# A change to a kernel

A Trainium2 kernel in Tile. Each change is traced through the code before it is run; then its result is given, and at the end why.

## The inputs

From the reference program:

~~~python
D_MODEL = 1024
BATCH = 1
SEQ = 1024
DEPTH = 1
MEM_LEN = 256
EXPAND = 2
D_MIX = EXPAND * D_MODEL
GLA_HEADS = 4
GLA_HEAD_K = 128
GLA_HEAD_V = 256
GLA_KEY_WIDTH = GLA_HEADS * GLA_HEAD_K
GLA_VAL_WIDTH = GLA_HEADS * GLA_HEAD_V
GLA_LOWRANK = 16
GLA_GATE_TAU = 16.0
HGRN_HEADS = 4
HGRN_HEAD_DIM = 128
HGRN_WIDTH = HGRN_HEADS * HGRN_HEAD_DIM
LB_FLOOR = 1e-30
XATTN_HEADS = 4
XATTN_HEAD_DIM = 128
XATTN_WIDTH = XATTN_HEADS * XATTN_HEAD_DIM
SPLIT_SIZES = (GLA_KEY_WIDTH, GLA_KEY_WIDTH, GLA_VAL_WIDTH, GLA_LOWRANK,
               HGRN_WIDTH, HGRN_WIDTH, HGRN_WIDTH,
               XATTN_WIDTH,
               D_MIX)
D_IN_PROJ = 6160
CHUNK = 16
NORM_EPS = 1e-6
kernel_name = "hybrid_gla_hgrn2_memxattn_parallel_heads"
_drawn_inputs = setup_inputs
def setup_inputs(seed: int = 0) -> dict:
    key = jax.random.key(seed)
    ks = jax.random.split(key, 14)
    f32 = jnp.float32
    nrm = lambda k, shape, scale: (jax.random.normal(k, shape, f32) * scale).astype(f32)
    return {
        "x": nrm(ks[0], (BATCH, SEQ, D_MODEL), 1.0),
        "mem": nrm(ks[1], (BATCH, MEM_LEN, D_MODEL), 1.0),
        "norm_w": 1.0 + nrm(ks[2], (DEPTH, D_MODEL), 0.1),
        "w_in": nrm(ks[3], (DEPTH, D_MODEL, D_IN_PROJ), D_MODEL ** -0.5),
        "gla_w_gate_up": nrm(ks[4], (DEPTH, GLA_LOWRANK, GLA_KEY_WIDTH), GLA_LOWRANK ** -0.5),
        "gla_b_gate": nrm(ks[5], (DEPTH, GLA_KEY_WIDTH), 0.1),
        "gla_norm_w": 1.0 + nrm(ks[6], (DEPTH, GLA_HEAD_V), 0.1),
        "hgrn_lower_bounds": nrm(ks[7], (DEPTH, HGRN_WIDTH), 0.5),
        "hgrn_norm_w": 1.0 + nrm(ks[8], (DEPTH, HGRN_HEAD_DIM), 0.1),
        "mem_norm_w": 1.0 + nrm(ks[9], (DEPTH, D_MODEL), 0.1),
        "w_mem_kv": nrm(ks[10], (DEPTH, D_MODEL, 2 * XATTN_WIDTH), D_MODEL ** -0.5),
        "xattn_norm_w": 1.0 + nrm(ks[11], (DEPTH, XATTN_HEAD_DIM), 0.1),
        "w_out": nrm(ks[12], (DEPTH, D_MIX, D_MODEL), D_MIX ** -0.5),
        "final_norm_w": 1.0 + nrm(ks[13], (D_MODEL,), 0.1),
    }
def setup_inputs(seed=0):
    import zlib
    import numpy as np
    out = dict(_drawn_inputs(seed))
    spreads = {}
    factors = {'gla_b_gate': 3.395}
    for name, (base, spread) in spreads.items():
        noise = np.random.default_rng([zlib.crc32(name.encode()), seed]).standard_normal(out[name].shape)
        drawn = base * np.exp(spread * noise) if base else spread * noise
        out[name] = __import__('jax').numpy.asarray(drawn.astype(out[name].dtype))
    for name, factor in factors.items():
        out[name] = (out[name] * factor).astype(out[name].dtype)
    return out
~~~

## The kernel

This version passes the check below. Parts that the changes do not touch are left out, as marked.

~~~python
from contextlib import ExitStack
import concourse.bass as bass
import concourse.tile as tile
from concourse import mybir
from concourse.masks import make_identity
F32 = mybir.dt.float32
F32R = mybir.dt.float32r
BF16 = mybir.dt.bfloat16
I32 = mybir.dt.int32
U32 = mybir.dt.uint32
U8 = mybir.dt.uint8
AF = mybir.ActivationFunctionType
ALU = mybir.AluOpType
AX = mybir.AxisListType
PSUM = bass.MemoryType.PSUM
P = 128
S = 1024
D = 1024
M = 256
KT = D // P
NB = S // P
HALF = S // 2
RANK = 16
EPS = 1e-6
AUX = 1536
QSCALE = 128 ** -0.5
LB_FLOOR = 1e-30
TAU = 16.0
WCOL = 1024
EARLY = 8
LO_ON_DVE = (0, 1, 4)
# ... lines 32 to 34 left out
DECAY_MIN_G = 2.0 ** -40
# ... lines 36 to 38 left out
GQ, GK, GV, GLR, HQ, HF, HI, XQ, GATE = 0, 512, 1024, 2048, 2064, 2576, 3088, 3600, 4112
V_NW, V_MNW, V_B, V_LB, V_GN, V_HN, V_XN = 0, 8, 16, 20, 24, 26, 27
# ... lines 41 to 43 left out
    kind, n = group
# ... lines 45 to 52 left out
    for kind, n in GROUPS:
# ... lines 54 to 71 left out
class Trunk:
    def __init__(self, tc, ctx, args, robust):
# ... lines 74 to 76 left out
        self.cp = ctx.enter_context(tc.tile_pool(name=tag + "c", bufs=1))
        self.sp = ctx.enter_context(tc.tile_pool(name=tag + "s", bufs=2))
        self.pp = ctx.enter_context(tc.tile_pool(name=tag + "pp", bufs=3, space=PSUM))
# ... lines 80 to 84 left out
        self.bg, self.tail = [], []
        self.sg_bufs = 2 if robust else 4
        self.o_bufs = 4 if robust else 5
    def t(self, tag, shape, dtype=F32, bufs=None):
        return self.sp.tile(shape, dtype, tag=tag, name=tag, **({"bufs": bufs} if bufs else {}))
    def c(self, name, shape, dtype=F32):
        return self.cp.tile(shape, dtype, tag=name, name=name)
    def ps(self, tag, shape):
        pool = self.pp if tag == "pp" else self.pa
        return pool.tile(shape, F32, tag=tag, name=tag)
# ... lines 95 to 110 left out
        hi = self.t("whi", [P, WCOL], F32R, bufs=3)
        lo = self.t("wlo", [P, WCOL], F32R, bufs=3)
        nc.scalar.copy(hi[:, :n], st[:, :n])
        eng = nc.vector if i in LO_ON_DVE else nc.gpsimd
# ... lines 115 to 140 left out
        hi, lo, n = self.ready.pop(i)
# ... lines 142 to 147 left out
    def split(self, to, x, eng):
        self.nc.scalar.copy(to[0], x)
        eng.tensor_tensor(to[1], x, to[0].bitcast(F32), op=ALU.subtract)
    def mm3(self, out, lhs, rhs, first, last):
        mm = self.nc.tensor.matmul
        mm(out, lhs[0], rhs[0], start=first, stop=False)
        mm(out, lhs[0], rhs[1], start=False, stop=False)
        mm(out, lhs[1], rhs[0], start=False, stop=last)
# ... lines 156 to 161 left out
        for _ in range(3):
# ... lines 163 to 178 left out
        nc.scalar.activation(out, tmp, AF.Exp, scale=-0.5)
# ... lines 180 to 183 left out
    def factors(self, sm, col, n):
        nc = self.nc
        acc = self.ps("pp", [P, HALF])
        for b in range(n):
            nc.tensor.matmul(acc[:, b : b + 1], sm[:, b * P : (b + 1) * P], self.ones[:, :1], start=True, stop=True)
        self.rsqrt_act(col[:, :n], acc[:, :n], col[:, 4 : 4 + n])
    def spread(self, ps, col, n):
        nc = self.nc
        diag = self.t("h", [P, HALF], bufs=2)
        for b in range(n):
            nc.vector.tensor_scalar(diag[:, b * P : (b + 1) * P], self.ident, col[:, b : b + 1], None, op0=ALU.mult)
        nc.tensor.matmul(ps, self.ones, diag[:, : n * P], start=True, stop=True)
    def warm(self, n):
        ps = self.ps("pp", [P, HALF])
        for _ in range(n):
# ... lines 199 to 201 left out
        self.ident = self.c("ident", [P, P])
        self.ones = self.c("ones", [P, P])
        self.glr = [self.c(f"glr{i}", [P, 96], F32R) for i in range(2)]
        self.vec = self.c("vec", [P, NVEC])
        self.small = self.c("small", [P, 16])
        self.eps = self.c("eps", [P, 1])
        self.tiny = {k: self.c("tiny" + k, [P, 64]) for k in "GH"}
        self.memT = [self.t("qk", [P, 4, M], bufs=4) for _ in range(2)]
# ... lines 210 to 277 left out
        gt = self.t("aux", [P, AUX], bufs=1)[:, :P]
# ... lines 279 to 291 left out
    def load_x(self, h, i):
        ks, sl = slice(4 * i, 4 * i + 4), slice(h * HALF, (h + 1) * HALF)
        self.nc.sync.dma_start(self.acc[:, ks, sl], self.a["xT"][:, ks, sl])
    def norm_x(self, h):
        nc = self.nc
        sl = slice(h * HALF, (h + 1) * HALF)
        sm = self.t("g", [P, HALF], bufs=2)
# ... lines 299 to 305 left out
        self.sm = sm
    def norm_x_factors(self):
        self.col = self.t("rs_r", [P, 8])
# ... lines 309 to 311 left out
        sl = slice(h * HALF, (h + 1) * HALF)
# ... lines 313 to 316 left out
        rb = self.ps("sc", [P, HALF])
# ... lines 318 to 328 left out
        mhi = [self.t("mh", [P, 2, M], F32R, bufs=4) for _ in range(4)]
        mlo = [self.t("ml", [P, 2, M], F32R, bufs=4) for _ in range(4)]
        hi = lambda k: mhi[k // 2][:, k % 2]
        lo = lambda k: mlo[k // 2][:, k % 2]
        sm = self.t("h", [P, M], bufs=2)
        rb = self.t("o", [P, M], bufs=self.o_bufs)
        col = self.c("col", [P, 8])
# ... lines 336 to 347 left out
        def scales():
            ps = self.ps("sc", [P, M])
            self.factors(sm, col, 2)
            self.spread(ps, col, 2)
            nc.scalar.copy(rb, ps)
        self.mk = self.t("v", [P, 8, M], bufs=1)
        self.mv = self.mk[:, 4:8].rearrange("p (a b) m -> p a (b m)", a=2)
        def key(i):
            def f():
                whi, wlo = self.w_next()
                if i % 2 == 0:
                    held.append(self.ps("tr" if i else "oT", [P, 2, M]))
                ps = held[i // 2][:, i % 2]
                for k in range(KT):
                    self.mm3(ps, (whi[:, k], wlo[:, k]), (hi(k), lo(k)), k == 0, k == KT - 1)
            return f
        accs, held = [], []
# ... lines 365 to 391 left out
        def part(h, q):
            def f():
                if h == 0 and q == 0:
                    st["w"] = self.w_next()
                if q == 0:
                    st["ps"] = self.ps("pp", [P, HALF])
                whi, wlo = st["w"]
                sl = slice(h * HALF, (h + 1) * HALF)
                for k in range(4 * q, 4 * q + 4):
                    w = (whi[k], wlo[k]) if isinstance(whi, list) else (whi[:, k], wlo[:, k])
                    self.mm3(
                        st["ps"], w, (self.hhi[:, k, sl], self.hlo[k // 2][:, k % 2, sl]), k == 0, k == KT - 1
                    )
                if q == 1:
                    evac(st["ps"], h)
            return f
# ... lines 408 to 416 left out
                ps = self.ps("pp", [P, HALF])
# ... lines 418 to 453 left out
        tr = self.ps("tr", [P, 512])
# ... lines 455 to 463 left out
                ps = self.ps("pp", [P, HALF])
# ... lines 465 to 492 left out
        sl = slice(h * HALF, (h + 1) * HALF)
        view = lambda x: x.rearrange("p (c h t) -> p c h t", h=2, t=64)
        gb, qb, kb = view(g["g"][s][h]), view(g["EQ"][s][:, sl]), view(g["EK"][s][:, sl])
        if h == 0:
            g.setdefault("T", {})[s] = self.t("T", [P, 2, NB], bufs=4)
        tt = g["T"][s][:, :, 4 * h : 4 * h + 4]
        tiny = self.tiny[g["kind"]]
# ... lines 500 to 522 left out
        kb = k.rearrange("p (c h t) -> p c h t", h=2, t=64)
        r = self.t("rng", [P, 4])
        nc.vector.tensor_reduce(r[:, 0:1], kb[:, :, 0], axis=AX.XY, op=ALU.max, apply_absolute_value=True)
        nc.vector.tensor_reduce(r[:, 1:2], g["T"][s], axis=AX.XY, op=ALU.min)
# ... lines 527 to 532 left out
        sc = [self.t(f"scr{s}", [P, 4, P], bufs=2) for _ in range(2)]
        tt = self.t("T", [P, 2, NB], bufs=4)
# ... lines 535 to 573 left out
                    ps = self.ps("sc", [P, 512])
# ... lines 575 to 594 left out
        first = []
# ... lines 596 to 628 left out
        first, second = [], []
# ... lines 630 to 670 left out
                    nc.vector.tensor_tensor(g["Q"][s][:, sl], ps, g["Q"][s][:, sl], op=ALU.mult)
# ... lines 672 to 687 left out
        cs = slice(c * P, (c + 1) * P)
        if g["kind"] == "X":
            g.setdefault("p", {})[c] = p = [self.t(n, [P, M], bufs=2) for n in ("kT", "S")]
            sc = self.ps("sc", [P, 2, M])
# ... lines 692 to 701 left out
                nc.tensor.matmul(sc[:, s], g["Q"][s][:, cs], self.mk[:, 2 * g["n"] + s], start=True, stop=True)
# ... lines 703 to 713 left out
            sc = self.ps("sc", [P, 2, P])
# ... lines 715 to 736 left out
            tr = self.ps("tr", [P, 2, P])
# ... lines 738 to 746 left out
    def step_T(self, g, c):
        if g["kind"] != "X":
            return
        nc = self.nc
        p = g["p"].pop(c)
        pT = [self.t("Y", [P, 2, P], bufs=2) for _ in range(2)]
        tr = self.ps("tr", [P, 2, 2, P])
        for s in range(2):
            for m in range(2):
                nc.tensor.transpose(tr[:, s, m], p[s][:, m * P : (m + 1) * P], self.ident)
        for s in range(2):
            nc.vector.tensor_copy(pT[s], tr[:, s])
        g.setdefault("pT", {})[c] = pT
    def by_parts(self, g):
        return g["kind"] == "G" and not self.robust
    def step_B(self, g, c):
        nc = self.nc
        cs = slice(c * P, (c + 1) * P)
        nh = 1 if g["kind"] == "G" else 2
# ... lines 766 to 773 left out
        else:
# ... lines 775 to 785 left out
                    nc.tensor.matmul(o[:, s], g["Q"][s][:, cs], g["S"][:, s], start=False, stop=True)
            if c < NB - 1:
                kT = g["kT"].pop(c)
                kv = self.ps("kv", [P, nh, w])
# ... lines 790 to 797 left out
                for s in range(nh):
                    T = g["T"][s]
                    T1, T2 = T[:, 0, c + 1 : c + 2], T[:, 1, c : c + 1]
# ... lines 801 to 810 left out
                        nc.vector.tensor_scalar(Y[:, s], g["S"][:, s], T2, None, op0=ALU.mult)
# ... lines 812 to 816 left out
        if c % 4 == 0:
            g["ss"] = self.t("ss", [P, 4, nh])
            g["o"] = {}
        osb = self.t("o", [P, nh, w], bufs=self.o_bufs)
        junk = self.t("junk", [P, 256], BF16, bufs=1)
        for s in range(nh):
            nc.scalar.activation(
                junk[:, s * w : (s + 1) * w], o[:, s], AF.Square, accum_out=g["ss"][:, c % 4, s : s + 1]
            )
        nc.vector.tensor_copy(osb, o)
# ... lines 827 to 832 stand in the diff
        w = 256 // nh
        n = 4 * nh
        os, ss, sums = g["o"], g["ss"], g["sum"][half] if g["kind"] == "X" else None
        sg = g["sg"]
        def norm():
            a = self.t("rs_a", [P, 8])
            r = self.t("rs_r", [P, 8])
            sv = ss.rearrange("p b h -> p (b h)")
            if g["kind"] == "X":
# ... lines 842 to 849 left out
            if g.get("last") and half:
# ... lines 851 to 854 left out
            if g["kind"] == "X":
                nc.vector.tensor_tensor(r, r, iv, op=ALU.mult)
# ... lines 857 to 863 stand in the diff
                for b in range(4):
                    ob = os[b].rearrange("p h w -> p (h w)")
                    nc.tensor.transpose(oT[:, b * P : (b + 1) * P], ob[:, e * P : (e + 1) * P], self.ident)
                col = {"G": V_GN + e, "H": V_HN, "X": V_XN}[g["kind"]]
                lo = self.t("ml", [P, HALF], F32R, bufs=4)
                hi = self.t("mh", [P, HALF], F32R, bufs=4)
                x = self.t("h", [P, HALF], bufs=2)
                nc.vector.scalar_tensor_tensor(
                    x, oT, self.vec[:, col : col + 1], sg[e, half], op0=ALU.mult, op1=ALU.mult
                )
                nc.scalar.copy(hi, x)
                eng = nc.vector if g.get("last") and half else nc.gpsimd
# ... lines 876 to 879 left out
    def gate_units(self, g):
        nc = self.nc
        g["sg"] = {}
        parts = []
        for e in range(2):
            def evac(ps, h, e=e):
                t = self.t("sg", [P, HALF], bufs=self.sg_bufs)
                nc.scalar.activation(t, ps, AF.Silu)
                g["sg"][e, h] = t
            parts.append(self.proj(evac))
        a, b = parts
        return a[:2] + b[:2], a[2:] + b[2:]
# ... lines 892 to 895 left out
            def f():
                if not st:
                    st[0], st[1] = self.w_next(), self.w_next()
                whi, wlo = st[h]
                ps = self.ps("pp", [P, HALF])[:, : c1 - c0]
                for e in range(2):
                    hi, lo = g["m"][e, b // 4]
                    sl = slice((b % 4) * P, (b % 4 + 1) * P)
                    self.mm3(ps, (hi[:, sl], lo[:, sl]), (whi[:, e, c0:c1], wlo[:, e, c0:c1]), e == 0, e == 1)
                dst = self.acc[:, b, h * HALF + c0 : h * HALF + c1]
                nc.vector.tensor_tensor(dst, dst, ps, op=ALU.add)
# ... lines 907 to 911 left out
        def square(b, i):
            def f():
                c0, c1 = cuts(b)[i : i + 2]
                if i == 0 and (b % 2 == 0 or b >= solo):
                    fin[b] = self.t("fss", [P, 2, 3])
                ss = fin[b][:, 0] if b in fin else fin[b - 1][:, 1]
                junk = self.t("sg", [P, HALF], bufs=self.sg_bufs)
                nc.scalar.activation(
                    junk[:, : c1 - c0], self.acc[:, b, c0:c1], AF.Square, accum_out=ss[:, i : i + 1]
                )
            return f
# ... lines 923 to 957 left out
    def run(self):
# ... lines 959 to 961 left out
        mem = self.memory()
# ... lines 963 to 970 left out
        def second_half():
            self.norm_x_apply(1)
            for i in range(2):
                nc.sync.dma_start(self.acc[:, 4 * i : 4 * i + 4], self.a["x"][:, 4 * i : 4 * i + 4])
# ... lines 975 to 1045 left out
        last = self.out_units(groups[-1], True)
# ... lines 1047 to 1052 left out
    def verdict(self):
# ... lines 1054 to 1056 left out
        ps = self.ps("pp", [P, HALF])
        nc.tensor.matmul(ps[:1, :NFLAG], self.ones[:, :1], self.gd, start=True, stop=True)
        nc.vector.tensor_reduce(cnt[:, 0:1], ps[:1, :NFLAG], axis=AX.X, op=ALU.add)
# ... lines 1060 to 1062 left out
LAYOUT = PLAN + [("v", GV, 256, 0, 4), ("v", GV, 256, 4, 4), ("glr",)]
SCRATCH = 512
NSLOT = 5
# ... lines 1066 to 1071 stand in the diff
        self.dp = ctx.enter_context(tc.tile_pool(name="fd", bufs=1, space=DRAM))
        self.ops, self.loads, self.raws = [], [], {}
        self.n_prep = self.n_load = self.live = 0
        self.slots = {}
    def load(self, entry, j):
        self.loads.append((entry, j))
        return len(self.loads) - 1
# ... lines 1079 to 1090 stand in the diff
            self.issue(self.n_load)
    def prepare(self, i):
        nc = self.nc
        raw, need, sub, free, make = self.ops[i]
        while self.n_load <= need:
            self.issue(self.n_load)
        if sub:
            d, a, b = (self.raws[j] for j in sub)
            nc.vector.tensor_tensor(d, a, b, op=ALU.subtract)
        if make:
            self.slots[i] = make(self.raws[raw])
        else:
            hi = self.t("whi", [P, HALF], F32R, bufs=NSLOT)
# ... lines 1104 to 1111 stand in the diff
        self.n_prep = i + 1
        self.live += 1
    def w(self, i, k):
        while self.n_prep <= i:
# ... lines 1116 to 1123 stand in the diff
        self.live -= 1
    def a_tile(self, dtype=F32R):
# ... lines 1126 to 1133 stand in the diff
        self.ones = self.c("ones", [P, P])
        self.vec = self.c("vec", [P, NVEC])
        self.small = self.c("small", [P, 16])
# ... lines 1137 to 1161 stand in the diff
        self.gcol = 0
        self.scm = [self.c(f"scm{i}", [P, 2, P]) for i in range(2)]
        mf = self.t("h", [P, P], bufs=2)
        nc.vector.memset(mf, 1.0)
        nc.gpsimd.affine_select(
            mf, mf, pattern=[[1, P]], compare_op=ALU.is_ge, fill=0.0, base=0, channel_multiplier=-1
# ... lines 1168 to 1183 left out
    def norm_x(self, h):
        nc = self.nc
        sm = self.t("acc", [P, HALF], bufs=3)
        for k in range(KT):
            if k == 0:
                nc.scalar.square(sm, self.x[h][0])
            else:
                sq = self.t("sg", [P, HALF], bufs=self.sg_bufs)
                nc.scalar.square(sq, self.x[h][k])
                nc.vector.tensor_tensor(sm, sm, sq, op=ALU.add)
        self.sm = sm
    def halves(self, name, x, eng):
# ... lines 1196 to 1255 stand in the diff
        def key(i):
            def f():
# ... lines 1258 to 1292 stand in the diff
        mm(out, lhs[0], rhs[1], start=False, stop=False, skip_group_check=skip)
        mm(out, lhs[1], rhs[0], start=False, stop=last, skip_group_check=skip)
    def pair(self, c1, c2, ev):
        nc, add = self.nc, self.add
        b11, b12 = self.load(("in", c1), 0), self.load(("in", c2), 0)
        b22, b21 = self.load(("in", c2), 1), self.load(("in", c1), 1)
        base = add(b11)
        add(b11, b12, (b11, b12, b11))
# ... lines 1301 to 1325 left out
        def part(p, q):
            def f():
                if p == 0 and q == 0:
                    st["ps"] = [self.ps("pp", [P, HALF]) for _ in range(3)]
                if q == 0:
                    st["w"] = self.w(base + p, 4)
                whi, wlo = st["w"]
                name, bank = prods[p]
                for k in (2 * q, 2 * q + 1):
                    self.mm3(
                        st["ps"][bank],
                        (whi[:, k], wlo[:, k]),
                        self.A[name][k],
# ... lines 1339 to 1341 left out
                    )
                if q == 1:
                    self.w_done(base + p)
# ... lines 1345 to 1350 stand in the diff
        c, d = (self.load(("v", col, 256, 4, 4), j) for j in range(2))
        base = add(a)
        add(b)
# ... lines 1354 to 1358 left out
        def part(p, j):
            def f():
                if p == 0 and j == 0:
                    g["v"] = self.t("v", [P, NB, 256], bufs=1)
                    st["ps"] = [self.ps(t, [P, 2, 256]) for t in ("o", "kv", "sc", "tr")]
                whi, wlo = self.w(base + p, 2)
                name = ("A11" if j < 2 else "S1") if p < 2 else "A12" if p < 4 else "A22"
                for i in range(2):
                    sl = slice((2 * j + i) % 4 * P, ((2 * j + i) % 4 + 1) * P)
                    for k in range(2):
                        hi, lo = self.A[name][2 * (p % 2) + k]
                        first, last = p == 0 and i == k == 0, (p == 3 or p == 5) and i == k == 1
# ... lines 1371 to 1396 left out
        base = self.add(r, make=pack(0))
        self.add(r, make=pack(1))
        self.add(r, free=(r,), make=pack(2))
# ... lines 1400 to 1403 left out
                ps = self.ps("pp", [P, HALF])
# ... lines 1405 to 1431 left out
    def gates_gla(self, g, n):
        nc = self.nc
        def part(h):
            def f():
# ... lines 1436 to 1444 left out
                ps = self.ps("pp", [P, HALF])
                sl = slice(h * HALF, (h + 1) * HALF)
                nc.tensor.matmul(ps, self.wup[:, n * P : (n + 1) * P], self.glrT[:, sl], start=True, stop=True)
                bias = self.vec[:, V_B + n : V_B + n + 1]
                gt = g["EQ"][0][:, sl]
                a = self.t("h", [P, HALF], bufs=2)
                nc.scalar.activation(a, ps, AF.Abs, bias=bias)
                nc.scalar.activation(gt, ps, AF.Relu, bias=self.nbias[:, n : n + 1], scale=-1.0)
                with self.tc.issue_after(g["set"]):
# ... lines 1454 to 1463 stand in the diff
        qb, kb = view(g["EQ"][s][:, h * HALF : (h + 1) * HALF]), view(ek)
        if s not in g.setdefault("T", {}):
            g["T"][s] = self.t("T", [P, 2, NB], bufs=4)
        tt = g["T"][s][:, :, 4 * h : 4 * h + 4]
        tiny = self.tiny[g["kind"]]
        def scans():
            nc.vector.memset(kb[:, :, 0, 63:64], 1.0)
            for c in range(4):
                nc.vector.tensor_tensor_scan(qb[:, c, 1], qb[:, c, 1], tiny, 1.0, op0=ALU.mult, op1=ALU.max)
                nc.vector.tensor_tensor_scan(
                    kb[:, c, 0, 0:63][:, ::-1],
                    qb[:, c, 0, 1:64][:, ::-1],
                    tiny[:, :63],
                    1.0,
                    op0=ALU.mult,
                    op1=ALU.max,
                )
            nc.vector.tensor_tensor(tt[:, 0], kb[:, :, 0, 0], qb[:, :, 0, 0], op=ALU.mult)
            nc.vector.tensor_copy(tt[:, 1], qb[:, :, 1, 63])
        return [
            scans,
            lambda: nc.vector.reciprocal(qb[:, :, 0], kb[:, :, 0]),
            lambda: nc.vector.reciprocal(kb[:, :, 1], qb[:, :, 1]),
        ]
    def plus(self, out, ps, u):
        self.nc.vector.tensor_tensor(out, ps, u, op=ALU.add)
    def summed(self, ps, u):
        if u is None:
            return ps
# ... lines 1493 to 1499 stand in the diff
            for i in range(2):
                if g["Q"][i] is None:
                    g["Q"][i] = self.t("qk", [P, S], bufs=4)
            out = g["Q"][e][:, h * HALF : (h + 1) * HALF]
            if u is None:
# ... lines 1505 to 1511 stand in the diff
        c = GATE + P * etiles((g["kind"], g["n"]))
        def ev(e, h, ps, u):
            t = g["sg"][e, h] = self.t("sg", [P, HALF], bufs=self.sg_bufs)
            if u is not None:
                self.plus(t, ps, u)
            nc.scalar.activation(t, ps if u is None else t, AF.Silu)
        return self.pair(c, c + P, ev)
    def qk_units(self, g, n):
        nc = self.nc
        done = []
        def ev(e, h, ps, u):
            t = (g["Q"], g["K"])[e][0][:, h * HALF : (h + 1) * HALF]
            nc.vector.tensor_tensor(t, self.summed(ps, u), t, op=ALU.mult)
            done.append(e)
            if e == 1 and done.count(1) == 2:
                self.check_range(g, 0, g["K"][0])
        return self.pair(GQ + P * n, GK + P * n, ev)
    def hq_units(self, g, n):
        nc = self.nc
        def ev(e, h, ps, u):
            t = g["Q"][e][:, h * HALF : (h + 1) * HALF]
            nc.vector.tensor_tensor(t, self.summed(ps, u), t, op=ALU.mult)
        return self.pair(HQ + P * 2 * n, HQ + P * (2 * n + 1), ev)
    def hf_units(self, g, n):
# ... lines 1536 to 1538 left out
        def ev(s, h, ps, u):
# ... lines 1540 to 1545 left out
            col = 2 * n + s
            lm, lr = self.lb_max[:, col : col + 1], self.lb_rest[:, col : col + 1]
            sl = slice(h * HALF, (h + 1) * HALF)
            gt, k, ek = g["EQ"][s][:, sl], g["K"][s][:, sl], g["EK"][:, (j % 2) * HALF : (j % 2 + 1) * HALF]
# ... lines 1550 to 1558 left out
            self.bg += self.decays(g, s, h, ek) + [keys]
        return self.pair(HF + P * 2 * n, HF + P * (2 * n + 1), ev)
    def split_q(self, g, c):
        if not hasattr(self, "qs"):
            t = self.t("wup", [P, HALF], F32R, bufs=1).rearrange("p (i s t) -> p i s t", i=2, s=2)
            self.qs = t[:, 0], t[:, 1]
# ... lines 1565 to 1570 stand in the diff
        nc = self.nc
        e0 = etiles((g["kind"], g["n"]))
        base = len(self.ops)
        for h in range(2):
            for j in range(2):
                r = self.load(("out", e0, h), j)
                self.add(r, free=(r,))
# ... lines 1578 to 1588 left out
        def unit(n, c0=0, c1=HALF):
            h, b = order[n]
            def f():
# ... lines 1592 to 1594 left out
                ps = self.ps("pp", [P, HALF])[:, : c1 - c0]
                for e in range(2):
                    hi, lo = g["m"][e, b // 4]
# ... lines 1598 to 1614 left out
        def square(b, i):
            def f():
                c0, c1 = cuts(b)[i : i + 2]
                if i == 0 and (b % 2 == 0 or b >= solo):
                    fin[b] = self.t("fss", [P, 2, 3])
                ss = fin[b][:, 0] if b in fin else fin[b - 1][:, 1]
                junk = self.t("sg", [P, HALF], bufs=self.sg_bufs)
                h = c0 // HALF
                x = acc[h, b][:, c0 - h * HALF : c1 - h * HALF]
                nc.scalar.activation(junk[:, : c1 - c0], x, AF.Square, accum_out=ss[:, i : i + 1])
            return f
# ... lines 1626 to 1661 left out
    def loop(self, g, fill):
# ... lines 1663 to 1670 left out
        for c in range(NB):
# ... lines 1672 to 1678 left out
            if pend and c > 3:
                pend.pop(0)()
            self.background()
        self.tail = self.step_C(g, 1)
    def run(self):
# ... lines 1684 to 1703 stand in the diff
            if i >= 1:
                if i >= 2:
                    n, kind = g["n"], g["kind"]
                    if kind == "G":
                        u = self.glr_units() if n == 0 else []
                        u += self.gates_gla(g, n) + self.v_units(g, GV + 256 * n)
                        u += self.gate_units(g) + self.qk_units(g, n)
                    else:
                        u = self.hf_units(g, n) + self.v_units(g, HI + 256 * n)
                        u += self.gate_units(g) + self.hq_units(g, n)
                    first.append(u)
# ... lines 1715 to 1733 stand in the diff
                self.background()
            self.loop(g, fill[i])
        for i, f in enumerate(last):
            f()
            if self.tail and (i == 0 or i >= 6):
                self.tail.pop(0)()
        assert self.gcol == NFLAG and self.n_prep == len(self.ops), (self.gcol, self.n_prep, len(self.ops))
# ... lines 1741 to 1812 left out
~~~

## The check

Each version is built for the chip and then run in the instruction-level simulator with its race detector on. The run must end, and the outputs must be finite and agree with the reference within bounds. A version can fail by a data race, a semaphore race, a deadlock, NaN or inf, wrong values, a read of memory that it has not written, or a refusal by the build. The simulator fills memory that was never written with NaN and refuses most reads of bytes that still belong to an earlier tile. Tile gives a tile its slot at its first write; tiles of one tag take their slots in the order in which the code first writes them, while other ready work may be reordered; a deadlock over slots is found when the kernel is built. The race detector takes semaphore waits and drains, with what follows from them, as order. Queue order serves between TensorE's matmuls and transposes, except in the row-tile case below; on another engine it does not order a compute instruction's write after an earlier compute instruction's read, whatever the distance. It also counts as data races, when nothing orders them, two engines on one PSUM bank and 32-partition quadrant, reads included; two matmuls from different row tiles of one tiling mode into one bank and quadrant; and two Pool instructions in which different Q7 cores both read or both write the same 16 partitions, the cores being counted from each operand's start partition. A wait on an engine's compute instruction covers its earlier compute instructions. Most reads of SBUF or PSUM bytes last written under another tensor's name are refused, padding included.

## Change 1, to the kernel above

~~~diff
--- before.py
+++ after.py
@@ -827,6 +827,8 @@
         g["o"][c % 4] = osb
     def eps_of(self, g):
         return EPS
+    def scale_o(self, x, r):
+        self.nc.vector.tensor_scalar(x, x, r, None, op0=ALU.mult)
     def step_C(self, g, half):
         nc = self.nc
         nh = 1 if g["kind"] == "G" else 2
@@ -857,7 +859,7 @@
             for b in range(4):
                 for s in range(nh):
                     i = b * nh + s
-                    nc.vector.tensor_scalar(os[b][:, s], os[b][:, s], r[:, i : i + 1], None, op0=ALU.mult)
+                    self.scale_o(os[b][:, s], r[:, i : i + 1])
         def gate(e):
             def f():
                 oT = self.ps("oT", [P, HALF])
@@ -1066,6 +1068,7 @@
 NRAW = 5
 LOOKAHEAD = 2
 DRAM = bass.MemoryType.DRAM
+CAP_G = TAU * 40 * 0.6931471805599453
 class Fast(Trunk):
     def __init__(self, tc, ctx, args):
         super().__init__(tc, ctx, args, False)
@@ -1079,12 +1082,12 @@
     def add(self, raw, need=None, sub=None, free=(), make=None):
         self.ops.append((raw, raw if need is None else need, sub, free, make))
         return len(self.ops) - 1
-    def issue(self, i, tag="wst", bufs=NRAW):
-        entry, j = self.loads[i]
+    def fetch_w(self, t, entry, j):
         n = P if entry[0] == "glr" else HALF
-        t = self.t(tag, [P, HALF], bufs=bufs) if tag == "wst" else self.a_tile(F32)
         self.nc.sync.dma_start(t[:, :n], self.a["w"][LAYOUT.index(entry), :, j * HALF : j * HALF + n])
-        self.raws[i] = t
+        return t
+    def issue(self, i):
+        self.raws[i] = self.fetch_w(self.t("wst", [P, HALF], bufs=NRAW), *self.loads[i])
         self.n_load = i + 1
     def prefetch(self):
         while self.n_load < len(self.loads) and len(self.raws) < NRAW:
@@ -1104,8 +1107,7 @@
             lo = self.t("wlo", [P, HALF], F32R, bufs=NSLOT)
             x = self.raws[raw]
             nc.scalar.copy(hi, x)
-            eng = nc.vector if i in self.on_dve else nc.gpsimd
-            eng.tensor_tensor(lo, x, hi.bitcast(F32), op=ALU.subtract)
+            nc.vector.tensor_tensor(lo, x, hi.bitcast(F32), op=ALU.subtract)
             self.slots[i] = (hi, lo)
         for j in free:
             del self.raws[j]
@@ -1116,8 +1118,7 @@
             self.prepare(self.n_prep)
         while self.n_prep < min(i + 1 + LOOKAHEAD, len(self.ops)) and self.live < NSLOT:
             self.prepare(self.n_prep)
-        if self.n_prep > 16:
-            self.prefetch()
+        self.prefetch()
         return [t.rearrange("p (k n) -> p k n", k=k) for t in self.slots[i]]
     def w_done(self, i):
         del self.slots[i]
@@ -1126,8 +1127,7 @@
         return self.cp.tile([P, HALF], dtype, tag="A", name="A", bufs=56)
     def load_x(self, h, ks):
         for k in ks:
-            t = self.x[h][k] = self.a_tile(F32)
-            self.nc.sync.dma_start(t, self.a["xT"][:, k, h * HALF : (h + 1) * HALF])
+            self.nc.sync.dma_start(self.x[h][k], self.a["xT"][:, k, h * HALF : (h + 1) * HALF])
     def setup(self):
         nc = self.nc
         self.ident = self.c("ident", [P, P])
@@ -1137,25 +1137,29 @@
         self.eps = self.c("eps", [P, 1])
         self.tiny = {k: self.c("tiny" + k, [P, 64]) for k in "GH"}
         self.memT = [self.t("qk", [P, 4, M], bufs=4) for _ in range(2)]
-        self.x = [[None] * KT for _ in range(2)]
         nc.scalar.dma_start(self.vec, self.a["vec"])
         self.act_set("natural_log_exp_and_others")
-        early = lambda a, b: [self.issue(i, "A") for i in range(a, b)]
-        for i in range(4):
-            nc.sync.dma_start(self.memT[i // 2][:, 2 * (i % 2) : 2 * (i % 2) + 2], self.a["memT"][:, 2 * i : 2 * i + 2])
-            if i == 0:
-                early(0, 2)
-        early(2, 8)
-        self.load_x(0, range(4))
-        early(8, 10)
-        self.load_x(0, range(4, 8))
-        early(10, 16)
-        self.load_x(1, range(8))
+        self.mw = {(name, i, j): self.a_tile(F32) for name in ("mk", "mv") for i in range(4) for j in range(2)}
+        self.x = [[self.a_tile(F32) for _ in range(KT)] for _ in range(2)]
+        def mem_w(name, *idx):
+            for i in idx:
+                for j in range(2):
+                    self.fetch_w(self.mw[name, i, j], (name, i), j)
+        def mem_t(*idx):
+            for i in idx:
+                nc.sync.dma_start(
+                    self.memT[i // 2][:, 2 * (i % 2) : 2 * (i % 2) + 2], self.a["memT"][:, 2 * i : 2 * i + 2]
+                )
+        mem_t(0)
+        mem_w("mk", 0)
+        mem_t(1, 2, 3)
+        mem_w("mk", 1, 2, 3)
+        self.mw_mv = mem_w
         make_identity(nc, self.ident)
         nc.vector.memset(self.ones, 1.0)
         self.warm(12)
         nc.vector.memset(self.eps, EPS)
-        nc.vector.memset(self.tiny["G"], DECAY_MIN_G)
+        nc.vector.memset(self.tiny["G"], CAP_G)
         nc.vector.memset(self.tiny["H"], DECAY_MIN)
         self.mask = self.c("mask", [P, P], U32)
         self.gd = self.c("gd", [P, NFLAG])
@@ -1196,60 +1200,69 @@
         hi, lo = self.a_tile(), self.a_tile()
         self.split((hi, lo), x, eng)
         self.A.setdefault(name, []).append((hi, lo))
-    def norm_x_apply(self, h):
+    def norm_scale(self, h, ks):
+        nc = self.nc
+        for k in ks:
+            t = self.x[h][k]
+            nc.vector.scalar_tensor_tensor(
+                t, t, self.vec[:, V_NW + k : V_NW + k + 1], self.rb, op0=ALU.mult, op1=ALU.mult
+            )
+    def norm_spread(self):
+        self.rb = self.ps("sc", [P, HALF])
+        self.spread(self.rb, self.col, 4)
+    def first_half(self):
+        nc = self.nc
+        self.A = {}
+        self.norm_spread()
+        self.norm_scale(0, range(4, 8))
+        for k in range(4, 8):
+            self.halves("A12", self.x[0][k], nc.gpsimd)
+        self.norm_scale(0, range(4))
+        for k in range(4):
+            self.halves("A11", self.x[0][k], nc.vector)
+    def second_half(self):
         nc = self.nc
         x, y = self.x
-        rb = self.ps("sc", [P, HALF])
-        self.spread(rb, self.col, 4)
-        def scale(k):
-            t = self.x[h][k]
-            nc.vector.scalar_tensor_tensor(t, t, self.vec[:, V_NW + k : V_NW + k + 1], rb, op0=ALU.mult, op1=ALU.mult)
-        if h == 0:
-            self.A = {}
-            for k in range(KT):
-                scale(k)
-                self.halves("A11" if k < 4 else "A12", x[k], nc.vector if k % 2 else nc.gpsimd)
-            return
+        self.norm_spread()
+        self.norm_scale(1, range(4, 8))
+        self.norm_scale(1, range(4))
         for k in range(4):
-            scale(k)
-            scale(k + 4)
             t = self.t("h", [P, HALF], bufs=2)
-            nc.vector.tensor_tensor(t, x[k], y[k], op=ALU.subtract)
-            nc.vector.tensor_tensor(y[k], y[k], y[k + 4], op=ALU.add)
-            self.halves("S1", y[k], nc.gpsimd)
-            self.halves("A22", y[k + 4], nc.gpsimd)
-            nc.vector.tensor_tensor(y[k], y[k], x[k], op=ALU.subtract)
-            self.halves("S2", y[k], nc.vector)
-            self.halves("S3", t, nc.gpsimd)
-            t = self.t("h", [P, HALF], bufs=2)
-            nc.vector.tensor_tensor(t, x[k + 4], y[k], op=ALU.subtract)
-            self.halves("S4", t, nc.vector)
+            nc.vector.tensor_tensor(t, y[k], y[k + 4], op=ALU.add)
+            self.halves("S1", t, nc.vector)
+            self.halves("A22", y[k + 4], nc.vector if k % 2 else nc.gpsimd)
+            nc.vector.tensor_tensor(y[k + 4], t, x[k], op=ALU.subtract)
+    def more_sums(self):
+        nc = self.nc
+        x, y = self.x
+        s4 = {}
+        for k in range(4):
+            self.halves("S2", y[k + 4], nc.vector)
+            s4[k] = self.t("h", [P, HALF], bufs=2) if k == 3 else y[k + 4]
+            nc.vector.tensor_tensor(s4[k], x[k + 4], y[k + 4], op=ALU.subtract)
+            nc.vector.tensor_tensor(y[k], x[k], y[k], op=ALU.subtract)
+        for k in range(4):
+            self.halves("S3", y[k], nc.vector)
+        for k in range(4):
+            self.halves("S4", s4[k], nc.vector)
     def memory(self):
         nc = self.nc
-        mhi = [self.t("mh", [P, 2, M], F32R, bufs=4) for _ in range(4)]
-        mlo = [self.t("ml", [P, 2, M], F32R, bufs=4) for _ in range(4)]
-        hi = lambda k: mhi[k // 2][:, k % 2]
-        lo = lambda k: mlo[k // 2][:, k % 2]
+        mm = nc.tensor.matmul
+        scaled = [self.t("mh", [P, 2, M], bufs=4) for _ in range(4)]
+        x_ = lambda k: self.memT[k // 4][:, k % 4]
+        xs = lambda k: scaled[k // 2][:, k % 2]
         sm = self.t("acc", [P, M], bufs=3)
         rb = self.t("o", [P, M], bufs=self.o_bufs)
         col = self.c("col", [P, 8])
         for k in range(KT):
-            x, w = self.memT[k // 4][:, k % 4], self.vec[:, V_MNW + k : V_MNW + k + 1]
-            nc.scalar.activation(hi(k), x, AF.Copy, scale=w)
-            nc.vector.scalar_tensor_tensor(lo(k), x, w, hi(k).bitcast(F32), op0=ALU.mult, op1=ALU.subtract)
+            nc.vector.tensor_scalar(xs(k), x_(k), self.vec[:, V_MNW + k : V_MNW + k + 1], None, op0=ALU.mult)
         for k in range(KT):
-            x = self.memT[k // 4][:, k % 4]
             if k == 0:
-                nc.scalar.square(sm, x)
+                nc.scalar.square(sm, x_(k))
             else:
                 sq = self.t("h", [P, M], bufs=2)
-                nc.scalar.square(sq, x)
+                nc.scalar.square(sq, x_(k))
                 nc.vector.tensor_tensor(sm, sm, sq, op=ALU.add)
-        def scales():
-            ps = self.ps("sc", [P, M])
-            self.factors(sm, col, 2)
-            self.spread(ps, col, 2)
-            nc.scalar.activation(rb, ps, AF.Copy, scale=QSCALE)
         self.mk = self.t("v", [P, 2, 4, M], F32R, bufs=1)
         self.mv = self.t("aux", [P, 2, HALF], bufs=1)
         accs, held = [], []
@@ -1258,35 +1271,34 @@
                 if i % 2 == 0:
                     held.append(self.ps("tr" if i else "oT", [P, 2, M]))
                 ps = held[i // 2][:, i % 2]
-                for j in range(2):
-                    whi, wlo = self.w(2 * i + j, 4)
-                    for k in range(4):
-                        kk = 4 * j + k
-                        self.mm3(ps, (whi[:, k], wlo[:, k]), (hi(kk), lo(kk)), kk == 0, kk == KT - 1)
-                    self.w_done(2 * i + j)
+                for k in range(KT):
+                    w = self.mw["mk", i, k // 4][:, (k % 4) * P : (k % 4 + 1) * P]
+                    mm(ps, w, xs(k), start=k == 0, stop=k == KT - 1)
             return f
         def val(i):
             def f():
                 if not accs:
                     accs.extend([self.ps(t, [P, HALF]) for t in ("o", "kv")])
-                for kk in range(2):
-                    k = 2 * i + kk
-                    w = [t[:, 0] for t in self.w(8 + k, 1)]
+                for j in range(2):
+                    k = 2 * i + j
                     for b in range(2):
-                        sl = slice(b * P, (b + 1) * P)
-                        self.mm3(accs[b], (hi(k)[:, sl], lo(k)[:, sl]), w, k == 0, k == KT - 1)
-                    self.w_done(8 + k)
-                if i == 0:
-                    scales()
-                    for j in range(4):
-                        t = self.t("h", [P, M], bufs=2)
-                        nc.vector.tensor_tensor(t, held[j // 2][:, j % 2], rb, op=ALU.mult)
-                        self.split((self.mk[:, 0, j], self.mk[:, 1, j]), t, nc.vector)
+                        mm(accs[b], xs(k)[:, b * P : (b + 1) * P], self.mw["mv", i, j], start=k == 0, stop=k == KT - 1)
                 if i == 3:
                     for b in range(2):
                         nc.scalar.activation(self.mv[:, b], accs[b], AF.Copy, scale=col[:, b : b + 1])
             return f
-        return [key(i) for i in range(4)] + [val(i) for i in range(4)]
+        def scales():
+            ps = self.ps("sc", [P, M])
+            self.factors(sm, col, 2)
+            self.spread(ps, col, 2)
+            nc.scalar.activation(rb, ps, AF.Copy, scale=QSCALE)
+        def finish(j):
+            def f():
+                t = self.t("h", [P, M], bufs=2)
+                nc.vector.tensor_tensor(t, held[j // 2][:, j % 2], rb, op=ALU.mult)
+                self.split((self.mk[:, 0, j], self.mk[:, 1, j]), t, nc.vector)
+            return f
+        return [key(i) for i in range(4)], [val(i) for i in range(4)], scales, [finish(j) for j in range(4)]
     def mm3(self, out, lhs, rhs, first, last, skip=False):
         mm = self.nc.tensor.matmul
         mm(out, lhs[0], rhs[0], start=first, stop=False, skip_group_check=skip)
@@ -1345,6 +1357,34 @@
                     after(p)
             return f
         return [part(p, q) for p in range(7) for q in range(2)]
+    def pair_direct(self, c1, c2, ev):
+        nc, add = self.nc, self.add
+        b11, b21, b12, b22 = (self.load(("in", c), j) for c in (c1, c2) for j in range(2))
+        base = add(b21)
+        add(b22)
+        add(b11)
+        add(b12)
+        add(b21, None, (b21, b21, b11), (b11, b21))
+        add(b22, None, (b22, b22, b12), (b12, b22))
+        ps = {}
+        def part(n, q):
+            h, e = n // 4, n % 2
+            i = (0, 1, 2, 3, 2, 3, 4, 5)[n]
+            name = ("A12", "A11", "S1", "A22")[n // 2]
+            first, last = n % 4 < 2, n % 4 > 1
+            def f():
+                if first and q == 0:
+                    ps[e] = self.ps("pp", [P, HALF])
+                whi, wlo = self.w(base + i, 4)
+                for k in (2 * q, 2 * q + 1):
+                    self.mm3(ps[e], (whi[:, k], wlo[:, k]), self.A[name][k], first and k == 0, last and k == 3)
+                if q == 1:
+                    if n not in (2, 3):
+                        self.w_done(base + i)
+                    if last:
+                        ev(e, h, ps[e], None)
+            return f
+        return [part(n, q) for n in range(8) for q in range(2)]
     def v_units(self, g, col):
         nc, add = self.nc, self.add
         a, b = (self.load(("v", col, 256, 0, 4), j) for j in range(2))
@@ -1454,10 +1494,43 @@
                     nc.scalar.activation(a, a, AF.Exp, scale=-1.0)
                 nc.scalar.activation(a, a, AF.Ln, bias=1.0)
                 nc.vector.tensor_tensor(gt, gt, a, op=ALU.add)
-                nc.scalar.activation(gt, gt, AF.Exp, scale=-1.0 / TAU)
-                self.bg += self.decays(g, 0, h, g["EK"][0][:, sl])
+                self.bg += self.decays_gla(g, h)
             return f
         return [part(0), part(1)]
+    def decays_gla(self, g, h):
+        nc = self.nc
+        sl = slice(h * HALF, (h + 1) * HALF)
+        qb, kb = (g[n][0][:, sl].rearrange("p (c h t) -> p c h t", h=2, t=64) for n in ("EQ", "EK"))
+        if h == 0:
+            g["T"] = {0: self.t("T", [P, 2, NB], bufs=4)}
+            g["TT"] = self.t("TT", [P, NB])
+        tt = g["T"][0][:, :, 4 * h : 4 * h + 4]
+        cap = self.tiny["G"]
+        def scans():
+            nc.vector.memset(kb[:, :, 0, 63:64], 0.0)
+            for c in range(4):
+                nc.vector.tensor_tensor_scan(kb[:, c, 1], qb[:, c, 1], cap, 0.0, op0=ALU.add, op1=ALU.min)
+                nc.vector.tensor_tensor_scan(
+                    kb[:, c, 0, 0:63][:, ::-1],
+                    qb[:, c, 0, 1:64][:, ::-1],
+                    cap[:, :63],
+                    0.0,
+                    op0=ALU.add,
+                    op1=ALU.min,
+                )
+            nc.vector.tensor_tensor(tt[:, 0], kb[:, :, 0, 0], qb[:, :, 0, 0], op=ALU.add)
+            nc.vector.tensor_copy(tt[:, 1], kb[:, :, 1, 63])
+        def exps():
+            r = 1.0 / TAU
+            nc.scalar.activation(tt, tt, AF.Exp, scale=-r)
+            nc.scalar.activation(qb[:, :, 0], kb[:, :, 0], AF.Exp, scale=r)
+            nc.scalar.activation(qb[:, :, 1], kb[:, :, 1], AF.Exp, scale=-r)
+            nc.scalar.activation(kb[:, :, 0], kb[:, :, 0], AF.Exp, scale=-r)
+            nc.scalar.activation(kb[:, :, 1], kb[:, :, 1], AF.Exp, scale=r)
+            if h == 1:
+                T = g["T"][0]
+                nc.vector.tensor_tensor(g["TT"][:, : NB - 1], T[:, 0, 1:], T[:, 1, : NB - 1], op=ALU.mult)
+        return [scans, exps]
     def decays(self, g, s, h, ek):
         nc = self.nc
         view = lambda x: x.rearrange("p (c h t) -> p c h t", h=2, t=64)
@@ -1493,7 +1566,7 @@
         t = self.t("h", [P, HALF], bufs=2)
         self.plus(t, ps, u)
         return t
-    def xq_units(self, g, n):
+    def xq_units(self, g, n, pair=None):
         nc = self.nc
         g["Q"] = [None, None]
         def ev(e, h, ps, u):
@@ -1505,7 +1578,7 @@
                 nc.scalar.copy(out, ps)
             else:
                 self.plus(out, ps, u)
-        return self.pair(XQ + P * 2 * n, XQ + P * (2 * n + 1), ev)
+        return (pair or self.pair)(XQ + P * 2 * n, XQ + P * (2 * n + 1), ev)
     def gate_units(self, g):
         nc = self.nc
         g["sg"] = {}
@@ -1565,6 +1638,82 @@
             self.mk_hi = self.mk[:, 0]
             self.mk_lo = [self.mk[:, 1, 0:2], self.mk[:, 1, 2:4]]
         super().split_q(g, c)
+    def step_T(self, g, c):
+        if g["kind"] != "X":
+            return
+        nc = self.nc
+        p = g["p"].pop(c)
+        pT = [self.t("Y", [P, 2, P], bufs=2) for _ in range(2)]
+        tr = self.ps("tr", [P, 2, 2, P])
+        for s in range(2):
+            for m in range(2):
+                nc.tensor.transpose(tr[:, s, m], p[s][:, m * P : (m + 1) * P], self.ident)
+        for s in range(2):
+            nc.scalar.copy(pT[s], tr[:, s])
+        g.setdefault("pT", {})[c] = pT
+    def step_B(self, g, c):
+        nc = self.nc
+        cs = slice(c * P, (c + 1) * P)
+        kind = g["kind"]
+        nh = 1 if kind == "G" else 2
+        w = 256 // nh
+        o = self.ps("o", [P, nh, w])
+        if kind == "X":
+            pT = g["pT"].pop(c)
+            for s in range(2):
+                hs = slice((2 * g["n"] + s) * P, (2 * g["n"] + s + 1) * P)
+                for m in range(2):
+                    nc.tensor.matmul(o[:, s], pT[s][:, m], self.mv[:, m, hs], start=m == 0, stop=m == 1)
+        else:
+            scm = g["scm"].pop(c)
+            v = g["v"][:, c].rearrange("p (h w) -> p h w", h=nh)
+            if kind == "G":
+                if c == 0:
+                    self.split(g["vs"], v[:, 0], nc.vector)
+                self.mm3(o[:, 0], g["scs"][c % 2], g["vs"], True, c == 0)
+                if c > 0:
+                    self.mm3(o[:, 0], g["Qs"][c % 2], g["Ss"], False, True)
+            else:
+                for s in range(nh):
+                    nc.tensor.matmul(o[:, s], scm[s], v[:, s], start=True, stop=c == 0)
+                    if c > 0:
+                        nc.tensor.matmul(o[:, s], g["Q"][s][:, cs], g["S"][:, s], start=False, stop=True)
+            if c < NB - 1:
+                kT = g["kT"].pop(c)
+                kv = self.ps("kv", [P, nh, w])
+                if kind == "G":
+                    self.mm3(kv[:, 0], (kT[:, 0], kT[:, 1]), g["vs"], True, True)
+                    self.split(g["vs"], g["v"][:, c + 1], nc.vector)
+                else:
+                    for s in range(nh):
+                        nc.tensor.matmul(kv[:, s], kT[:, s], v[:, s], start=True, stop=True)
+                Y = kv
+                if c > 0:
+                    Y = self.t("Y", [P, nh, w], bufs=2)
+                    nc.vector.tensor_tensor(Y, kv, g["S"], op=ALU.add)
+                Sn = self.t("S", [P, nh, w], bufs=2)
+                if kind == "G":
+                    nc.scalar.activation(Sn, Y, AF.Copy, scale=g["TT"][:, c : c + 1])
+                    self.split(g["Ss"], Sn[:, 0], nc.vector)
+                else:
+                    for s in range(nh):
+                        T = g["T"][s]
+                        T1, T2 = T[:, 0, c + 1 : c + 2], T[:, 1, c : c + 1]
+                        nc.vector.tensor_scalar(Sn[:, s], Y[:, s], T2, T1, op0=ALU.mult, op1=ALU.mult)
+                g["S"] = Sn
+        if c % 4 == 0:
+            g["ss"] = self.t("ss", [P, 4, nh])
+            g["o"] = {}
+        osb = self.t("o", [P, nh, w], bufs=self.o_bufs)
+        nc.scalar.copy(osb, o)
+        junk = self.t("junk", [P, 256], BF16, bufs=1)
+        for s in range(nh):
+            nc.scalar.activation(
+                junk[:, s * w : (s + 1) * w], osb[:, s], AF.Square, accum_out=g["ss"][:, c % 4, s : s + 1]
+            )
+        g["o"][c % 4] = osb
+    def scale_o(self, x, r):
+        self.nc.scalar.activation(x, x, AF.Copy, scale=r)
     def eps_of(self, g):
         return EPS / QSCALE**2 if g["kind"] == "G" else EPS
     def out_units(self, g, last):
@@ -1684,20 +1833,12 @@
         nc = self.nc
         self.scm_i = 0
         self.sums = {}
-        self.on_dve = {0, 2, 4, 6, 8, 10, 12, 14}
         groups = [{"kind": kind, "n": n} for kind, n in GROUPS]
         groups[-1]["last"] = True
-        for i in range(4):
-            for j in range(2):
-                r = self.load(("mk", i), j)
-                self.add(r, free=(r,))
-        for i in range(4):
-            for j in range(2):
-                r = self.load(("mv", i), j)
-                self.add(r, free=(r,))
         first, fill = [], []
         x0, x1 = groups[:2]
-        first.append(self.xq_units(x0, 0) + self.gate_units(x0))
+        q0 = self.xq_units(x0, 0, self.pair_direct)
+        first.append(self.gate_units(x0))
         fill.append(self.xq_units(x1, 1) + self.gate_units(x1))
         first.append([])
         for i, g in enumerate(groups):
@@ -1715,19 +1856,31 @@
                 fill.append(self.out_units(groups[i - 1], False))
         last = self.out_units(groups[-1], True)
         self.setup()
-        mem = self.memory()
-        for f in mem[:3]:
+        key, val, scales, finish = self.memory()
+        self.load_x(0, range(8))
+        self.mw_mv("mv", 0, 1)
+        self.load_x(1, range(8))
+        self.mw_mv("mv", 2, 3)
+        self.prefetch()
+        for f in key:
             f()
         self.norm_x(0)
-        mem[3]()
+        val[0]()
+        scales()
         self.norm_x_factors()
-        self.norm_x_apply(0)
-        for f in mem[4:7]:
-            f()
+        val[1]()
+        self.first_half()
+        val[2]()
         self.norm_x(1)
         self.norm_x_factors()
-        mem[7]()
-        self.norm_x_apply(1)
+        val[3]()
+        self.second_half()
+        for n, f in enumerate(q0):
+            f()
+            if n == 7:
+                self.more_sums()
+        for f in finish:
+            f()
         for i, g in enumerate(groups):
             self.emit(first[i])
             while self.bg or self.tail:
~~~

### Trace

1. The hunks in order.
- `scale_o` is a hook in the base class. `step_C` calls it.
- `CAP_G` = 443.6.
- `fetch_w` and `issue` split the weight load (tag "wst", 5 slots).
- `prepare` subtracts on VectorE only. `w` always prefetches.
- `load_x` writes tiles made in `setup`. `setup` makes 16 `mw` and 16 `x` tiles of tag "A" (56 slots) and fills `tiny["G"]` with `CAP_G`.
- `norm_x_apply` becomes `first_half`, `second_half` and `more_sums`.
- `memory` uses fp32 matmuls on scaled tiles (tag "mh"), and its `finish` closures run late.
- `pair_direct` is new (tag "pp").
- `decays_gla` is new (tags "T", "TT").
- `xq_units` takes `pair`. Fast gets its own `step_T`, `step_B` and `scale_o`. `run` is reordered.

2. Does tag "A" run out? First writes: 8 "mk", 8 `x[0]`, 4 "mv", 8 `x[1]`, 4 "mv", so 32. `first_half` adds A12 and A11, 16 tiles, so 48. `second_half` comes after `val[3]`, the last reader of `mw`, so those 16 are free: 32 held, plus S1 and A22 (16), gives 48. S2 adds 8: 56, exactly full. In the S2 loop, `x[0]` has its last reads (`x[k + 4]`, `x[k]`), which frees 8.

3. The S3 and S4 part follows. S3 takes those 8, and each `y[k]` dies after its split, giving 4 free. `s4[3]` is a tile of tag "h", so `y[7]` was last read in the loop: 5 free. S4[0] takes 2 and frees `y[4]`: 4 left. S4[1] leaves 3, S4[2] leaves 2, S4[3] takes both. It ends at 0 with no tile waiting on a later reader. The "h" tile is what makes the count fit. Slots come from a free pool, so release order need not match write order. The old code also needed that: its tile 67 would have followed `x[0][3]`, still unread.

4. Can `s4[3]` starve tag "h" (2 slots)? Between its write and S4[3] only `halves` takes tiles, and those are "A" tiles. `more_sums` ends before the next q0 unit, and q0's `ev` with `u` None is `nc.scalar.copy(out, ps)`. No second holder appears.

5. Are the sums right? S1 = `y[k] + y[k+4]`; S2 = `t - x[k]` = S1 - A11; S4 = `x[k+4] - S2`; S3 = `x[k] - y[k]`. The removed code formed the same four. S2's split reads `y[k + 4]` before S4 overwrites it in place, and Tile orders that.

6. `pair_direct`: the loads come out as b11=(c1,0), b21=(c1,1), b12=(c2,0), b22=(c2,1), matching `pair`. n=0,1 use A12 with b21,b22; n=2,3 use A11 with b11,b12, and `ev` gives half 0. n=4,5 use S1 with b11,b12 (i=2,3); n=6,7 use A22 with b21-b11 and b22-b12. (A21+A22)B1 + A22(B2-B1) = A21·B1 + A22·B2, so half 1 is right. `A["A12"]` was appended for k=4..7, so index 0..3 fits.

7. Slots of `whi` (5): w(0) prepares ops 0,1,2; w(1) op 3; w(2) op 4; w(3) op 5, with 2,3,4,5 live, 4 in all. `if n not in (2, 3)` keeps 2 and 3 for n=4,5. At n=6 live is 4,5 plus op 6. No overflow. Raws: five are issued by `prefetch`; op 4 writes b21 in place after op 0 read it, then frees two; op 5 frees two more. The gate pair's op 7 needs load 5, issued after op 4's frees.

8. PSUM. `ps[0]` and `ps[1]` take two of three "pp" banks and are evacuated at n=2,3 and 6,7. `start` comes only with `first and k == 0`, each group in its own bank. The key groups hold "oT" and "tr" until `finish`; meanwhile `scales` and `norm_spread` use "sc", `factors` uses "pp", and val uses "o" and "kv". Nothing asks for "oT" or "tr" before `finish`. In one key bank, group i=1 starts after i=0 is complete. The Trainium skill's PSUM page says a first matmul clears bits, not data, so group 0's finished values stay.

9. `n == 7` in q0 is unit part(3,1), so `more_sums` comes after the A12 and A11 products and before S1, which `second_half` already wrote.

10. Are the memory inputs written first? `mem_t(0)` then `mem_t(1, 2, 3)` cover `memT`; "mk" is loaded in `setup`; `self.mw_mv("mv", 0, 1)` and `(2, 3)` cover "mv". The slice `(k % 4) * P` equals the former `k=4` view. `col` is written in `scales` before `val[3]`; `rb` before `finish`. `mk` is written before the first loop reads it.

11. `decays_gla`: `gt` = relu(-z) + ln(1+exp(-|z|)), positive. The scan is min(state + gt, 443.6), and exp(-443.6/16) = 2^-40, the former `DECAY_MIN_G`. The former running products were floored at that value, so the limits agree. For half 0, kb is the suffix sum with `memset(kb[:, :, 0, 63:64], 0.0)`; qb = exp(+r·kb), kb = exp(-r·kb), as the reciprocal did. For half 1, qb = exp(-), kb = exp(+). `qb[:, :, 0]` is overwritten only after `tt[:, 0]` used it. The largest factor is 2^40, finite.

12. `TT`: at h=1 both halves of T are exponentiated, since `bg` gets h=0's list first. Entries 0..6 are written, and `step_B` reads `TT[:, c]` only under `c < NB - 1`. Two default slots cover the current and next group. Does `qk_units` multiply before `exps`? It comes after v and gate units, and the list is shorter than before (2 per half against 3). The body of `background` is left out.

13. `step_B`: Sn = (kv + S)·T1[c+1]·T2[c]; the keys are relative to the chunk's middle, so this carries the state to the next middle. At c=0, `Y = kv` is a PSUM input to ScalarE or VectorE, one PSUM operand each, legal. `vs` for c+1 is written after kv's matmuls read the old one, and `Ss` after o's; Tile adds those waits. Who makes `scs`, `Qs`, `vs`, `Ss` and the split kT lies in left-out lines; `by_parts` and `split_q` show that such parts exist.

14. ScalarE changes: `osb` is copied, then squared from SBUF, the same value. `scale_o` uses Copy with a `[P,1]` scale, in place, legal. `step_T` copies PSUM to SBUF, legal. The ACT page warns that a function absent from the active set gives garbage, yet says the compiler back end loads the set needed; the bare Exp in `exps` is covered by that.

15. Forecast: no fault closes on the printed lines. The riskiest new access is S4's "A" tiles at zero slack, closed by `s4[k] = self.t("h", ...) if k == 3 else y[k + 4]`. What remains open is the hidden G parts and the `background` order. A pass is expected.

Verdict before the run: it passes the check (chance of passing: 82 in 100).

### Result

The version passed the check.

## Why change 1 passed

A near version read memory that it had not written, or went out of bounds:

~~~text
RuntimeError: Attempt to read data for sbuf tensor col_170 (id: 59) accessed memory that's uninitialized
~~~

From that version to this one:

~~~diff
--- before.py
+++ after.py
@@ -1867,4 +1867,5 @@
         self.norm_x(0)
         val[0]()
+        scales()
         self.norm_x_factors()
         val[1]()
@@ -1878,5 +1879,4 @@
             f()
             if n == 7:
-                scales()
                 self.more_sums()
         for f in finish:
~~~

The easiest place to break was the call order in `run`. `val(3)` evacuates with `nc.scalar.activation(self.mv[:, b], accs[b], AF.Copy, scale=col[:, b : b + 1])`. The tile is `col = self.c("col", [P, 8])`, and its only printed writer is `self.factors(sm, col, 2)` inside the closure `scales`. The former `val(0)` called `scales()` itself. The change takes that call out, so `run` must place it before `val[3]()`.

This version calls `scales()` right after `val[0]()`. The near version called it in `if n == 7:`, inside the q0 loop that starts after `val[3]()` and `self.second_half()`. There the scale operand was read before any write, and the simulator refuses that. The message names `col_170` as uninitialized, which fits this tile: the other column vector, `self.col`, carries the tag "rs_r". The message does not name the reading instruction; the `val(3)` activation is the only printed reader of `col` in that `memory` outside `scales`, where `factors` writes it before `spread` reads it. Tile orders a read after writes already in the code, so it cannot supply a write that comes later. The rule comes from the check and the message, not from a skill page.

`rb`, also written in `scales`, is read only by `finish`, which follows in both versions.

On a chip. No chip run of this version is shown, and a pass in the simulator leaves that open.

The trace in hindsight. The forecast was right. Step 10 decided it: "`col` is written in `scales` before `val[3]`"; the near version's run bears this out. Step 15 ranked the "A" tiles as riskiest, while the near version broke at `col`.

Step 2, "S2 adds 8: 56, exactly full": each S2 trip takes two and frees `x[k + 4]` and `x[k]`, so the count with releases peaks at 50; 56 is reached only at the last S4 pair. Step 3, "its tile 67 would have followed `x[0][3]`": eight early tiles come first, so `x[0][3]` is tile 12 and 12 + 56 = 68; tile 67 matches `x[0][2]`. That counts from one; counted from zero the step's pairing holds, and either way the tile still has reads to come, as the step says.

Steps 12 and 13 rested partly on left-out lines (`background`, the G splits); the pass settles both doubts for the simulator.

To carry over. When a change lifts a call out of one closure into a separate one that the driver must order, list each tile that it writes and check that the new call stands before the first reader, here `col` before `val[3]()`.
